# A change to a kernel

A Trainium2 kernel in raw Bass. Each change is traced through the code before it is run; then its result is given, and at the end why.

## The inputs

From the reference program:

~~~python
D_MODEL = 1024
BATCH = 1
SEQ = 512
DEPTH = 1
DEC_BATCH = 8
DEC_SEQ = 16
PAST_LEN = 512
CHUNK = 64
QBLOCK = 128
DA_HEADS = 4
DA_DV = D_MODEL // 2 // DA_HEADS
DA_DH = DA_DV // 2
DA_QK = DA_HEADS * 2 * DA_DH
DA_WIDTH = DA_HEADS * DA_DV
GDN_HEADS = 4
GDN_DV = D_MODEL // 2 // GDN_HEADS
GDN_DK = GDN_DV
GDN_WIDTH = GDN_HEADS * GDN_DV
GDN_QKV = GDN_HEADS * (2 * GDN_DK + GDN_DV)
CONV_W = 4
IN_COLS = 2 * DA_QK + DA_WIDTH + GDN_QKV + 2 * GDN_HEADS + GDN_WIDTH
MIX_WIDTH = DA_WIDTH + GDN_WIDTH
X_HEADS = 4
X_DH = D_MODEL // X_HEADS
N_MEM = 256
N_GROUPS = 4
E_PER_GROUP = 8
N_EXPERTS = N_GROUPS * E_PER_GROUP
TOP_K = 2
D_EXPERT = 256
NORM_EPS = 1e-6
NEG_INF = -1e30
kernel_name = 'hybrid_diffattn_gdn_hmoe_stream_step'
~~~

The reference program's inputs, by name, type and shape:

~~~text
x_prompt: float32 [1, 512, 1024]
x_sample: float32 [8, 16, 1024]
cache_diff_k: float32 [1, 8, 512, 4, 128]
cache_diff_v: float32 [1, 8, 512, 4, 128]
state_gdn_conv: float32 [1, 8, 3, 1536]
state_gdn: float32 [1, 8, 4, 128, 128]
cache_mem_k: float32 [1, 8, 256, 4, 256]
cache_mem_v: float32 [1, 8, 256, 4, 256]
mem_prompt: float32 [1, 256, 1024]
g_mix: float32 [1, 1024]
w_in: float32 [1, 1024, 3592]
lam_q1: float32 [1, 64]
lam_k1: float32 [1, 64]
lam_q2: float32 [1, 64]
lam_k2: float32 [1, 64]
g_subln: float32 [1, 128]
conv_w: float32 [1, 4, 1536]
a_log: float32 [1, 4]
dt_bias: float32 [1, 4]
g_gdn_out: float32 [1, 128]
w_out: float32 [1, 1024, 1024]
g_cross: float32 [1, 1024]
g_mem: float32 [1, 1024]
w_ck: float32 [1, 1024, 1024]
w_cv: float32 [1, 1024, 1024]
w_cq: float32 [1, 1024, 1024]
w_co: float32 [1, 1024, 1024]
g_ffn: float32 [1, 1024]
w_grp: float32 [1, 1024, 4]
b_grp: float32 [1, 4]
w_rt: float32 [1, 1024, 32]
b_rt: float32 [1, 32]
w_gate: float32 [1, 32, 1024, 256]
w_up: float32 [1, 32, 1024, 256]
w_down: float32 [1, 32, 256, 1024]
g_final: float32 [1024]
~~~

## The kernel

This version passes the check below. Parts that the changes do not touch are left out, as marked.

~~~python
from contextlib import ExitStack
import numpy as np
import concourse.bass as bass
from concourse import mybir
F32 = mybir.dt.float32
U32 = mybir.dt.uint32
ALU = mybir.AluOpType
ACT = mybir.ActivationFunctionType
AX = mybir.AxisListType
P = 128
D = 1024
KC = D // P
NT = 5
NTP = 4
SEQ = 512
NB = 8
TB = 16
PAST = 512
H = 4
MEM = 256
CONV = 4
# ... lines 22 to 29 left out
EPS = 1e-6
BIG = 1.0e30
LAM_INIT = 0.8 - 0.6
GW = 3 + SEQ + NB * (TB + 3)
GS = 3 + SEQ
def constant_columns():
    p = np.arange(P)[:, None]
    f = np.arange(P)[None, :]
# ... lines 38 to 43 stand in the diff
    cols["low_p"] = np.where(f < p, 0.0, -BIG)
    cols["low_s"] = np.where((f < p) & same, 0.0, -BIG)
    cols["up_p"] = np.where(f >= p, 0.0, -BIG)
    cols["up_s"] = np.where((f >= p) & same, 0.0, -BIG)
# ... lines 48 to 50 left out
    cols["stream_off"] = np.repeat(np.where(np.arange(NB)[:, None] == f // TB, 0.0, -BIG).reshape(1, -1), P, 0)
    cols["stream_row"] = (p // TB == np.arange(NB)[None, :]) * 1.0
    row = np.arange(P)
    h, m, q = row // 32, (row // 16) % 2, row % 16
    cols["pick"] = (h * 16 + q)[:, None] == np.arange(64)[None, :]
    cols["map0"] = (m == 0)[:, None]
    cols["map1"] = (m == 1)[:, None]
# ... lines 58 to 64 stand in the diff
    cols["iota32"] = np.repeat(np.arange(NE)[None] * 1.0, P, 0)
    cols["block"] = np.repeat(np.arange(BLKPAD + 1)[None] * 1.0, P, 0)
    cols["pair"] = p + P * np.arange(TOPK * NT)[None, :] + 1
    cols["slot0"] = np.repeat(CAP * np.arange(NBLK)[None] * 1.0, P, 0)
    cols["iota_cap"] = np.repeat(np.arange(CAP)[None] * 1.0, P, 0)
    slot = np.arange(CAP)[:, None] + CAP * np.arange(NBLK)[None]
# ... lines 71 to 78 left out
NCONST = _at
class Steps:
    def __init__(self, sem, name, names):
        self.groups = []
        self.of = {}
        for i, group in enumerate(names.split("|")):
            group = group.split()
            self.groups.append([sem(f"{name}{i or ''}"), len(group), 0])
# ... lines 87 to 89 left out
    def arm(self, eng):
        for sem, n, _ in self.groups:
            eng.sem_inc(sem, 2 * n)
    def __getitem__(self, name):
        return self.groups[self.of[name][0]][0]
    def after(self, it, name):
        i, k = self.of[name]
        n = self.groups[i][1]
        return it * n + (k + 1 + 2 * n)
    def step(self, name):
        i, k = self.of[name]
        group = self.groups[i]
        assert group[2] % group[1] == k, (name, k, group)
        group[2] += 1
        return group[0]
def weight_jobs():
# ... lines 106 to 111 left out
    mix = [("mix", t, n) for n in range(2) for t in range(NT)]
    memory = [("mk", t, n) for n in range(2) for t in range(2)] + [("mv", t, n) for n in range(2) for t in range(2)]
    return {"project": project, "mix": mix, "memory": memory, "cq": wide("cq", KC),
            "co": [("co", t, n) for n in range(2) for t in range(NTP)] + [("co", NTP, n) for n in range(2)]}
JOBS = weight_jobs()
ORDER = [job for group in ("project", "mix", "memory", "cq", "co") for job in JOBS[group]]
JOB_BANK = [n % (2 if job[0] in ("conv", "gz", "gab") else 4) for n, job in enumerate(ORDER)]
def bank_before(n):
    return max((m for m in range(n) if JOB_BANK[m] == JOB_BANK[n]), default=None)
# ... lines 121 to 129 stand in the diff
    ["dq", "dk", "dv", "conv0", "conv1", "conv2", "gz"] + [f"da{b}" for b in range(NB)]
    + ["mix0", "mix1", "mk0", "mk1", "mv0", "mv1", "cq0", "cq1"] + [f"x{b}" for b in range(NB)]
):
    UNIT[_u] = _n
WSLOT = 6 * D
def unit_of(job):
    what, a, b = job
    if what == "conv":
        return UNIT[f"conv{a // 4}"]
    if what in ("mix", "mk", "mv"):
# ... lines 140 to 142 left out
    return None if what in ("gab", "co") else UNIT[what]
# ... lines 144 to 149 left out
def build_encoder_step(nc, a):
    ctx = ExitStack()
    with ctx:
        def sb(name, shape, dt=F32):
            return ctx.enter_context(nc.sbuf_tensor("sb_" + name, shape, dt))
        def sem(name):
            return ctx.enter_context(nc.semaphore(name))
        def steps(name, names):
            return Steps(sem, name, names)
        const = sb("const", [P, NCONST])
        x_buf = sb("x", [P, NT * D])
        x = x_buf[:, :].rearrange("p (t d) -> p t d", t=NT)
        act_a = sb("act_a", [P, KC, NT * P])
        act_b = sb("act_b", [P, KC * NT * P])
        attn = sb("attn", [P, 3 * NT * 512])
        conv = sb("conv", [P, 12 * GW])
        gz = sb("gz", [P, NT, 512])
        W = sb("W", [P, 2, WSLOT])
        scr = sb("scr", [P, 3, D])
        small = sb("small", [P, 768])
        gains = sb("gains", [P, 4, KC])
# ... lines 171 to 173 left out
        def C(name, h=None):
            at, n = CONST_AT[name]
            v = const[:, at:at + n]
            return v if h is None else v.unsqueeze(1).to_broadcast([P, h, n])
        free = [0]
        def little(n):
            free[0] += n
            assert free[0] <= 768
            return small[:, free[0] - n:free[0]]
        ident = C("ident")
        dq = attn[:, 0:2560].rearrange("p (h t) -> p h t", h=H)
        dk = attn[:, 2560:5120].rearrange("p (h t) -> p h t", h=H)
        dv = attn[:, 5120:7680].rearrange("p (t c) -> p t c", t=NT)
        dk_tok = act_b[:, 0:2560].rearrange("p (t c) -> p t c", t=NT)
        cv = conv[:, :].rearrange("p (m c) -> p m c", m=12)
# ... lines 189 to 194 stand in the diff
        s_w = [sem(f"w_loaded{k}") for k in range(2)]
        s_kv = [sem(f"kv_loaded{k}") for k in range(2)]
        s_hist = sem("conv_history_loaded")
        s_job = sem("jobs_computed")
        s_taken = {"act": sem("jobs_taken_by_act"), "dve": sem("jobs_taken_by_dve")}
        s_out = sem("outputs_stored")
        n_out = [0]
        def taken(n):
            return s_taken[evacuator(n)]
        def taken_count(n):
            return TAKEN[evacuator(n)][n]
        def all_taken(eng, last):
            for e in ("act", "dve"):
                if TAKEN[e][last]:
# ... lines 209 to 265 stand in the diff
            return W[:, n % 2, 0:4096].rearrange("p (c n) -> p c n", c=KC)
        spare = [W[:, 0, 4096:], W[:, 1, 4096:]]
        s_co = [sem(f"w_co_loaded{n}") for n in range(2)]
        def co_chunk(n, c):
            return spare[c // 4][:, 512 * (c % 4):512 * (c % 4) + 512] if n == 0 else conv[:, 512 * c:512 * c + 512]
        def run_jobs(pe, names, src, between=None, only=None):
            at = -1
            for n, job in enumerate(ORDER):
                what, ja, jb = job
# ... lines 275 to 278 left out
                if what == "co" and ja == NTP:
                    pe.wait_ge(xs_act["o"], xs_act.after(NB - 1, "o"))
# ... lines 281 to 286 left out
                if m is not None:
                    pe.wait_ge(taken(m), taken_count(m))
# ... lines 289 to 312 left out
        def take_jobs(me, eng, names, dst, between=None, only=None):
            at = -1
            for n, job in enumerate(ORDER):
                if job[0] not in names or evacuator(n) != me or (only is not None and n not in only):
                    continue
                at += 1
                if between is not None:
                    between(at)
                eng.wait_ge(s_job, n + 1)
                for i, (o, b, scale) in enumerate(dst(job, bank[JOB_BANK[n]])):
                    if job[0] in ("mix", "co"):
                        ins = nc.vector.tensor_tensor(o, b, o, ALU.add)
                    elif me == "act":
                        ins = nc.scalar.mul(o, b, scale) if scale != 1.0 else nc.scalar.copy(o, b)
                    elif scale != 1.0:
                        ins = nc.vector.tensor_scalar(o, b, scale, None, ALU.mult)
                    else:
                        ins = nc.vector.tensor_copy(o, b)
                ins.then_inc(s_taken[me], 1)
        def project_dst(job, b):
            what, ja, jb = job
# ... lines 334 to 379 left out
        s_small = sem("small_loaded")
# ... lines 381 to 391 left out
        N_SMALL = 16 * (4 + 2 + 2 + CONV + 1)
# ... lines 393 to 395 left out
        def prep_dve_a(dve):
            p_dve.arm(dve)
            dve.wait_ge(s_small, N_SMALL)
            dve.wait_ge(s_const, 16)
            l4 = lam4.rearrange("p (a b c) -> p a b c", a=2, b=2)
            nc.vector.tensor_tensor(l4[:, :, 0, :], l4[:, :, 0, :], l4[:, :, 1, :], ALU.mult).then_inc(p_dve.step("lam0"), 1)
            dve.wait_ge(p_dve["lam0"], p_dve.after(0, "lam0"))
            nc.vector.tensor_reduce(lamp, l4[:, :, 0, :], AX.X, ALU.add).then_inc(p_dve.step("lam1"), 1)
            dve.wait_ge(p_act["lam"], p_act.after(0, "lam"))
            nc.vector.scalar_tensor_tensor(nlam, lame[:, 1:2], -LAM_INIT, lame[:, 0:1], ALU.add, ALU.subtract).then_inc(p_dve.step("nlam"), 1)
            dve.wait_ge(p_dve["nlam"], p_dve.after(0, "nlam"))
            nc.vector.tensor_tensor(row_sign, C("map1"), nlam, ALU.mult).then_inc(p_dve.step("sign"), 1)
            dve.wait_ge(p_dve["sign"], p_dve.after(0, "sign"))
            nc.vector.tensor_tensor(row_sign, row_sign, C("map0"), ALU.add).then_inc(p_dve.step("sign2"), 1)
            nc.vector.tensor_scalar(gdn_g[:, 0:128], gdn_g[:, 0:128], 1.0 - LAM_INIT, None, ALU.mult).then_inc(p_dve.step("gsub"), 1)
            dve.wait_ge(p_pe["hist"], p_pe.after(0, "hist"))
            for b in range(NB):
                ins = nc.vector.tensor_copy(cv[:, :, GS + 19 * b:GS + 19 * b + 3],
                                            bank[7][:, 0:288].rearrange("p (m r) -> p m r", m=12)[:, :, 3 * b:3 * b + 3])
            ins.then_inc(p_dve.step("hist"), 1)
# ... lines 416 to 419 left out
            nc.scalar.activation(nexp_a, alog, ACT.Exp).then_inc(p_act.step("ea"), 1)
        def prep_pe_a(pe):
# ... lines 422 to 427 stand in the diff
        def prep_pe_b(pe):
            for t in range(NT):
                pe.wait_ge(taken(ORDER.index(("dk", t, 0))), taken_count(ORDER.index(("dk", t, 0))))
                if t >= 2:
                    pe.wait_ge(p_dve[f"kT{t - 2}"], p_dve.after(0, f"kT{t - 2}"))
                else:
                    pe.wait_ge(n_dve["mix"][f"ev{NT - 1}b"], n_dve["mix"].after(0, f"ev{NT - 1}b"))
# ... lines 435 to 446 left out
        def turn_k_dve(dve):
            for t in range(NT):
                dve.wait_ge(p_pe[f"kT{t}"], p_pe.after(0, f"kT{t}"))
                nc.vector.tensor_copy(dk[:, :, t * P:(t + 1) * P], quarters(bank[4 + t % 2])).then_inc(p_dve.step(f"kT{t}"), 1)
# ... lines 451 to 607 left out
        def head_norm_dve(dve, s, s_act, s_pool, t, b, gain, osq, on, part=None):
            if part != 1:
                dve.wait_ge(s_act["sq"], s_act.after(t, "sq"))
                nc.vector.tensor_reduce(oss, h4(osq), AX.X, ALU.add).then_inc(s.step("ss"), 1)
# ... lines 612 to 618 left out
            nc.gpsimd.tensor_scalar(oss, oss, 1.0 / P, EPS, ALU.mult, ALU.add).then_inc(s.step("ms"), 1)
            pool.wait_ge(s["ms"], s.after(t, "ms"))
            nc.gpsimd.tensor_tensor(oss, oss, C("minus_half")[:, 0:4], ALU.pow).then_inc(s.step("rn"), 1)
        def da_act(act):
# ... lines 623 to 625 left out
            for u in range(UN + 2):
# ... lines 627 to 629 left out
                if u < UN:
# ... lines 631 to 633 left out
                    for m in range(2):
                        nc.scalar.activation(prob[q][:, m, 0:n], bank[2 + m][:, 0:n], ACT.Exp, bias=nmax[q][:, m:m + 1],
                                             accum_out=psum_p[q][:, m:m + 1]).then_inc(d_act.step(f"p{m}"), 1)
# ... lines 637 to 688 left out
        def streams_sync(sp, first_unit, ck, cvv, s_pe):
            def one(b, k):
# ... lines 691 to 695 left out
                def src(c):
                    v = c[0][b] if isinstance(b, int) else c[0][bass.ds(b, 1)].rearrange("o t h c -> (o t) h c")
                    return v.rearrange("(t p) h c -> p t (h c)", p=P)
# ... lines 699 to 745 left out
        def das_act_stage(act, b, stage):
# ... lines 747 to 749 left out
            elif stage == 4:
                act.wait_ge(das_dve["mxm"], das_dve.after(b, "mxm"))
                nc.scalar.activation(s_P[:, 0:512], bank[7][:, :], ACT.Exp, bias=s_mx[:, 0:1],
                                     accum_out=s_sum[:, 0:1]).then_inc(das_act.step("p"), 1)
                nc.scalar.activation(s_P[:, 512:640], s_sn, ACT.Exp, bias=s_mx[:, 0:1],
                                     accum_out=s_sum[:, 1:2]).then_inc(das_act.step("pn"), 1)
# ... lines 756 to 843 left out
        stage = attn[:, 0:1536].rearrange("p (m t) -> p m t", m=12)
# ... lines 845 to 980 left out
        def gdn_act_tile(act, t, sample, side):
            s, sp_, sd, spo = (gs_act, gs_pe, gs_dve, gs_pool) if sample else (g_act, g_pe, g_dve, g_pool)
            if sample:
                for i in range(3):
                    src = cv[:, 4 * i:4 * i + 4, GS:GW].rearrange("p m (b c) -> p m b c", b=NB)[:, :, :, 0:TB]
# ... lines 986 to 988 left out
                nc.scalar.copy(stage[:, :, :], cv[:, :, tile_cols(t)]).then_inc(s.step("stage"), 1)
# ... lines 990 to 1033 left out
            dst = act_a[:, 4:8, SEQ:] if sample else act_a[:, 4:8, tile_cols(t)]
# ... lines 1035 to 1047 left out
                    nc.gpsimd.tensor_tensor(rqk, rqk, C("minus_half"), ALU.pow).then_inc(s.step("rn"), 1)
# ... lines 1049 to 1052 left out
                    nc.gpsimd.tensor_tensor(goss, goss, C("minus_half")[:, 0:4], ALU.pow).then_inc(s.step("orn"), 1)
# ... lines 1054 to 1078 left out
            nc.vector.tensor_reduce(rqk, gsq2.rearrange("p (h c) -> p h c", h=8), AX.X, ALU.add).then_inc(s.step("ss"), 1)
# ... lines 1080 to 1156 left out
        def gdn_dve_states(dve):
# ... lines 1158 to 1163 left out
            for h in range(H):
# ... lines 1165 to 1174 left out
                tt(vM, over(vnew), C("stream_row").unsqueeze(2).to_broadcast([P, NB, P]), ALU.mult).then_inc(gh_dve.step("vM"), 1)
# ... lines 1176 to 1193 left out
        mem_rows = act_b[:, 2048:4096].rearrange("p (t d) -> p t d", t=2)
        mem_act = act_b[:, 0:2048].rearrange("p (c t) -> p c t", c=KC)
        mk_tok = conv[:, 0:2048].rearrange("p (t d) -> p t d", t=2)
        mkT = conv[:, 2048:4096].rearrange("p (c m) -> p c m", c=KC)
        mv = conv[:, 4096:6144].rearrange("p (t d) -> p t d", t=2)
        m_pe = steps("mem_pe", "t0 t1 t2 t3")
        m_dve = steps("mem_dve", "t0 t1 t2 t3")
        s_mem = sem("memory_rows_loaded")
        s_xback = sem("x_reloaded")
        def mem_turn_pe(pe):
# ... lines 1204 to 1210 stand in the diff
                    c, m = 2 * g + i // 2, i % 2
                    mm = nc.tensor.transpose(quarters(bank[4 + g % 2])[:, i, :], mk_tok[:, m, c * P:(c + 1) * P], ident)
# ... lines 1213 to 1226 left out
        def xp_pe(pe):
# ... lines 1228 to 1230 left out
            pe.wait_ge(n_dve["cross"][f"ev{NT - 1}b"], n_dve["cross"].after(0, f"ev{NT - 1}b"))
# ... lines 1232 to 1297 left out
        xs_act = steps("x_stream_act", "f0 f2 p pv o")
# ... lines 1299 to 1303 left out
        def xs_pe_stage(pe, b, k, stage):
            kk, vv = kv_slot(UNIT["x0"], k, True)
            if stage < 4:
                f = stage
                if f == 0:
                    pe.wait_ge(s_kv[k], (b - k) * 16 + 32 + 32 * (NB // 2))
                    pe.wait_ge(xs_act["o"], xs_act.after(b - 1, "o"))
                elif f % 2:
                    pe.wait_ge(xs_act[f"f{f - 1}"], xs_act.after(b, f"f{f - 1}"))
                else:
                    pe.wait_ge(xs_dve[f"f{f - 1}"], xs_dve.after(b, f"f{f - 1}"))
                for i in range(4):
                    src = kk[:, i % 2, (2 * f + i // 2) * P:(2 * f + i // 2 + 1) * P]
                    mm = nc.tensor.transpose(quarters(bank[6])[:, i, :], src, ident)
                mm.then_inc(xs_pe.step(f"f{f}"), 1)
            elif stage == 4:
                pe.wait_ge(xs_dve["f3"], xs_dve.after(b, "f3"))
                pe.wait_ge(xs_act["f2"], xs_act.after(b, "f2"))
                for c in range(2):
                    for h in range(H):
                        mm = nc.tensor.matmul(bank[7][32 * h:32 * h + 32, 0:MEM], c_q[:, 2 * h + c, :], c_KT[:, 2 * h + c, :],
                                              start=c == 0, stop=c == 1, skip_group_check=True)
                mm.then_inc(xs_pe.step("sc"), 1)
            elif stage == 5:
                pe.wait_ge(xs_dve["pn"], xs_dve.after(b, "pn"))
                for m in range(2):
                    mm = nc.tensor.transpose(bank[6][:, m * P:(m + 1) * P], c_P[:, m * P:(m + 1) * P], ident)
                mm.then_inc(xs_pe.step("pT"), 1)
            elif stage == 6:
                pe.wait_ge(xs_dve["pT"], xs_dve.after(b, "pT"))
                for m in range(2):
                    for h in range(H):
                        mm = nc.tensor.matmul(bank[7][32 * h:32 * h + 32, 0:MEM], c_aT[:, m * P + 32 * h:m * P + 32 * h + 32],
                                              vv[:, m, MEM * h:MEM * h + MEM], start=m == 0, stop=m == 1, skip_group_check=True)
                mm.then_inc(xs_pe.step("pv"), 1)
            else:
                pe.wait_ge(xs_act["pv"], xs_act.after(b, "pv"))
                for e in range(2):
                    mm = nc.tensor.transpose(bank[6][:, e * P:(e + 1) * P], c_o[:, e * P:(e + 1) * P], ident)
                mm.then_inc(xs_pe.step("oT"), 1)
        def xs_act_stage(act, b, stage):
            if stage in (0, 2):
                act.wait_ge(xs_pe[f"f{stage}"], xs_pe.after(b, f"f{stage}"))
                nc.scalar.copy(c_KT[:, 2 * stage:2 * stage + 2, :],
                               bank[6][:, :].rearrange("p (c m) -> p c m", c=2)).then_inc(xs_act.step(f"f{stage}"), 1)
            elif stage == 4:
                act.wait_ge(xs_dve["mx"], xs_dve.after(b, "mx"))
                nc.scalar.activation(c_P, bank[7][:, 0:MEM], ACT.Exp, bias=c_mx, accum_out=c_sum).then_inc(xs_act.step("p"), 1)
            elif stage == 6:
                act.wait_ge(xs_pe["pv"], xs_pe.after(b, "pv"))
                nc.scalar.copy(c_o, bank[7][:, 0:MEM]).then_inc(xs_act.step("pv"), 1)
            elif stage == 7:
                act.wait_ge(xs_pe["oT"], xs_pe.after(b, "oT"))
                src = bank[6][:, 0:2 * P].rearrange("p (e h t) -> p e h t", e=2, h=H)
                dst = act_a[:, :, SEQ + b * TB:SEQ + (b + 1) * TB].rearrange("p (h e) t -> p e h t", h=H)
                for e in range(2):
                    ins = nc.scalar.copy(dst[:, e, :, :], src[:, e, :, 0:TB])
                ins.then_inc(xs_act.step("o"), 1)
        def xs_dve_stage(dve, b, stage):
            if stage == 0:
                dve.wait_ge(xs_pe["sc"], xs_pe.after(b - 1, "sc"))
                nc.vector.tensor_copy(c_q[:, :, 0:TB], xq[:, :, SEQ + b * TB:SEQ + (b + 1) * TB]).then_inc(xs_dve.step("q"), 1)
            elif stage in (1, 3):
                dve.wait_ge(xs_pe[f"f{stage}"], xs_pe.after(b, f"f{stage}"))
                nc.vector.tensor_copy(c_KT[:, 2 * stage:2 * stage + 2, :],
                                      bank[6][:, :].rearrange("p (c m) -> p c m", c=2)).then_inc(xs_dve.step(f"f{stage}"), 1)
            elif stage == 4:
                dve.wait_ge(xs_pe["sc"], xs_pe.after(b, "sc"))
                nc.vector.tensor_reduce(c_mx, bank[7][:, 0:MEM], AX.X, ALU.max, negate=True).then_inc(xs_dve.step("mx"), 1)
            elif stage == 5:
                dve.wait_ge(xs_act["p"], xs_act.after(b, "p"))
                nc.vector.reciprocal(c_sum, c_sum).then_inc(xs_dve.step("r"), 1)
                dve.wait_ge(xs_dve["r"], xs_dve.after(b, "r"))
                nc.vector.tensor_scalar(c_P, c_P, c_sum, None, ALU.mult).then_inc(xs_dve.step("pn"), 1)
# ... lines 1378 to 1384 stand in the diff
        at_r = [0]
        def rs(*shape):
            n = int(np.prod(shape))
# ... lines 1388 to 1424 left out
        s_rows = [sem(f"rows_stored{k}") for k in range(2)]
# ... lines 1426 to 1454 left out
        def route_dve(dve):
# ... lines 1456 to 1571 left out
            tt(in_block, in_block, C("pair").unsqueeze(2).to_broadcast([P, 2 * NT, NBLK]), ALU.mult).then_inc(r_dve.step("pairs"), 1)
# ... lines 1573 to 1577 left out
            tt(ov, ov, C("empty")[r_], ALU.mult).then_inc(r_dve.step("e1"), 1)
# ... lines 1579 to 1590 left out
            nc.vector.tensor_copy(token_all[r_, 0:NBLK], tf).then_inc(r_dve.step("token"), 1)
            dve.wait_ge(r_dve["token"], r_dve.after(0, "token"))
# ... lines 1593 to 1605 stand in the diff
        xgT = [act_b[:, 640 * i:640 * i + 640].rearrange("p (c s) -> p c s", c=KC) for i in range(2)]
# ... lines 1607 to 1612 left out
        s_ew = [sem(f"expert_loaded{k}") for k in range(2)]
        s_xg = [sem(f"tokens_gathered{k}") for k in range(2)]
        s_go = sem("indirect_dma_may_go")
# ... lines 1616 to 1684 left out
        def moe_act(act):
# ... lines 1686 to 1691 left out
            with act.Fori(0, n) as i:
                for k in range(2):
# ... lines 1694 to 1698 left out
                    act.wait_ge(s_rows[k], i * 16 + H_ROWS[k])
                    nc.scalar.copy(yb[k][0:CAP, 0:512], bank[4][0:CAP, :]).then_inc(e_act.step("y0"), 1)
        def moe_dve(dve):
# ... lines 1702 to 1713 left out
            with dve.Fori(0, n) as i:
                for k in range(2):
# ... lines 1716 to 1721 left out
                    dve.wait_ge(s_rows[k], i * 16 + H_ROWS[k])
# ... lines 1723 to 1726 left out
        back = [Wf[:, 1024 * i:1024 * i + 1024] for i in range(2 * NT)]
# ... lines 1728 to 1733 stand in the diff
        f_pool = steps("final_pool", "ms rn")
        s_store = [sem(f"y_stored{i}") for i in range(2)]
        def final_pool(pool):
            n = rounds(pool)
            for k in range(2):
                pool.wait_ge(s_rows[k], n * 16 + H_ROWS[k])
# ... lines 1740 to 1743 left out
            for i in range(2 * NT):
# ... lines 1745 to 1753 stand in the diff
                for k, w in ((0, w1), (1, w2)):
# ... lines 1755 to 1757 left out
            f2_dve.arm(dve)
            dve.wait_ge(f_pool["rn"], f_pool.after(0, "rn"))
            dve.wait_ge(s_gfin, 16)
# ... lines 1761 to 1774 stand in the diff
            sp.wait_ge(e_pe["d1"], e_pe.after(2 * n - 1, "d1"))
            sp.dma_start(gfin_row, a["g_final"].partition_broadcast(P)).then_inc(s_gfin, 16)
            for t in range(NT):
                sp.wait_ge(f2_dve["y"], f2_dve.after(t, "y"))
                dst = a["y_prompt"][0][t * P:(t + 1) * P, :] if t < NTP else a["y_sample"].rearrange("b t d -> (b t) d")
                sp.dma_start(dst, scr[:, t % 2, :]).then_inc(s_store[t % 2], 16)
            sp.wait_ge(s_store[0], 16 * 3)
            sp.wait_ge(s_store[1], 16 * 2)
        def store(eng, dst, src):
            n_out[0] += 16
            eng.dma_start(dst, src).then_inc(s_out, 16)
# ... lines 1786 to 1789 left out
        def rest_dst(job, b):
            what, ja, jb = job
            if what in ("mix", "co"):
                return [(x[:, ja, 512 * jb:512 * jb + 512], b[:, :], 1.0)]
            if what == "cq":
                n = 512 if jb == 0 else P
                return [(xq[:, ja, 512 * jb:512 * jb + n], b[:, 0:n], 1.0 / 16)]
# ... lines 1797 to 1803 stand in the diff
            for i, n in enumerate(("g_mix", "g_mem", "g_cross", "g_ffn")):
# ... lines 1805 to 1810 stand in the diff
            for i in range(3):
                load_weight(sp, f"conv{i}", w_in, cols(3 + i))
            load_weight(sp, "gz", w_in, slice(3080, 3592))
            for t in range(NT):
                for what, src, out in (("dk", dk_tok, "new_diff_k"), ("dv", dv, "new_diff_v")):
                    sp.wait_ge(taken(ORDER.index((what, t, 0))), taken_count(ORDER.index((what, t, 0))))
                    dst = (a[out + "_p"][0, 0].rearrange("t h c -> t (h c)")[t * P:(t + 1) * P] if t < NTP
# ... lines 1818 to 1825 left out
            sp.wait_ge(das_pe["sc"], das_pe.after(NB - 1, "sc"))
            for h in range(H):
                sp.dma_start(states[:, h, :, :], a["state_gdn"][0].rearrange("b h k v -> h k b v")[h]).then_inc(s_state, 16)
            sp.wait_ge(gs_act["mix"], gs_act.after(0, "mix"))
# ... lines 1830 to 1838 left out
            sp.dma_start(mem_rows[:, :, :], a["mem_prompt"][0].rearrange("(t p) d -> p t d", p=P)).then_inc(s_mem, 16)
# ... lines 1840 to 1842 left out
            sp.dma_start(gffn_row, a["g_ffn"][0].partition_broadcast(P)).then_inc(s_route, 16)
# ... lines 1844 to 1859 left out
            sp.dma_start(conv[:, 0:4096].rearrange("p (c n) -> p c n", n=512), w_co[:, :, cols(1)]).then_inc(s_co[1], 16)
            streams_sync(sp, UNIT["x0"], a["cache_mem_k"], a["cache_mem_v"], xs_pe)
            moe_sync(sp)
            final_sync(sp)
# ... lines 1864 to 1874 stand in the diff
            pe.wait_ge(o_act["mix"], o_act.after(NTP - 1, "mix"))
            pe.wait_ge(das_copy["v"], das_copy.after(0, "v"))
            gdn_pe_prompt(pe)
# ... lines 1878 to 1907 stand in the diff
            act.wait_ge(s_out, 16 * (2 * NT + 2))
            act.wait_ge(d_pe["pv"], d_pe.after(UN - 1, "pv"))
            act.wait_ge(o_pe["oT"], o_pe.after(NTP - 1, "oT"))
            act.wait_ge(das_copy["v"], das_copy.after(0, "v"))
# ... lines 1912 to 1939 stand in the diff
            prep_dve_b(dve)
# ... lines 1941 to 1944 left out
            gdn_dve(dve)
# ... lines 1946 to 1978 stand in the diff
SCRATCH = {"h_rows": ((NT * P, D), F32), "pair_rows": ((NPAIR + 2 * CAP, D), F32)}
OUTPUTS = [
    ("y_prompt", (1, SEQ, D)), ("y_sample", (NB, TB, D)),
# ... lines 1982 to 1996 left out
    for name, value in arrays.items():
# ... lines 1998 to 2005 left out
~~~

## The check

Each version is built for the chip and then run in the instruction-level simulator with its race detector on. The run must end, and the outputs must be finite and agree with the reference within bounds. A version can fail by a data race, a semaphore race, a deadlock, NaN or inf, wrong values, a read of memory that it has not written, or a refusal by the build. The simulator fills memory that was never written with NaN and refuses most reads of bytes that still belong to an earlier tile. The race detector takes semaphore waits and drains, with what follows from them, as order. Queue order serves between TensorE's matmuls and transposes, except in the row-tile case below; on another engine it does not order a compute instruction's write after an earlier compute instruction's read, whatever the distance. It also counts as data races, when nothing orders them, two engines on one PSUM bank and 32-partition quadrant, reads included; two matmuls from different row tiles of one tiling mode into one bank and quadrant; and two Pool instructions in which different Q7 cores both read or both write the same 16 partitions, the cores being counted from each operand's start partition. A wait on an engine's compute instruction covers its earlier compute instructions. Most reads of SBUF or PSUM bytes last written under another tensor's name are refused, padding included.

## Change 1, to the kernel above

~~~diff
--- before.py
+++ after.py
@@ -38,6 +38,7 @@
     same = p // TB == f // TB
     cols = {}
     cols["ident"] = (p == f) * 1.0
+    cols["minus_half"] = np.full((P, 8), -0.5)
     cols["ones"] = np.ones((P, P))
     cols["cum_p"] = (p <= f) * 1.0
     cols["cum_s"] = ((p <= f) & same) * 1.0
@@ -58,7 +59,6 @@
     cols["capacities"] = np.repeat(CAP * np.arange(NT * P // CAP)[None] * 1.0, P, 0)
     cols["minus_one"] = np.full((P, 1), -1.0)
     cols["eps"] = np.full((P, 1), EPS)
-    cols["minus_half"] = np.full((P, 8), -0.5)
     cols["qk_scale"] = np.repeat(np.array([[P] * 4 + [1.0] * 4]), P, 0)
     cols["iota8"] = np.repeat(np.arange(8.0)[None], P, 0)
     cols["group"] = np.repeat((np.arange(NE) // EPG)[None] * 1.0, P, 0)
@@ -121,9 +121,8 @@
 def evacuator(n):
     return "dve" if ORDER[n][0] in ("mix", "co") or n % 2 else "act"
 TAKEN = {e: np.cumsum([evacuator(n) == e for n in range(len(ORDER))]).tolist() for e in ("act", "dve")}
-FIRST_OF = {}
-for _n, _job in enumerate(ORDER):
-    FIRST_OF.setdefault(_job[0], _n)
+MEM_JOBS = [n for n, job in enumerate(ORDER) if job[0] in ("mk", "mv")]
+CO_JOBS = [n for n, job in enumerate(ORDER) if job[0] == "co"]
 LAST_OF = {job[0]: n for n, job in enumerate(ORDER)}
 UNIT = {}
 for _n, _u in enumerate(
@@ -189,6 +188,7 @@
         bank = [ctx.enter_context(nc.psum_tensor(f"bank{i}", [P, 512], F32)) for i in range(8)]
         def quarters(b):
             return b[:, :].rearrange("p (h c) -> p h c", h=4)
+        s_ident = sem("identity_loaded")
         s_const = sem("const_loaded")
         s_gain = sem("gains_loaded")
         s_x = [sem(f"x_loaded{t}") for t in range(NT)]
@@ -209,57 +209,72 @@
                     eng.wait_ge(s_taken[e], TAKEN[e][last])
         NORMS = {"mix": NT, "mem": 2, "cross": NT, "ffn": NT}
         n_act = {k: steps(f"norm_{k}_act", " ".join(f"sq{t}" for t in range(n))) for k, n in NORMS.items()}
-        n_pool = {k: steps(f"norm_{k}_pool", "ms rstd " + " ".join(f"g{t}" for t in range(n) if k == "ffn"))
-                  for k, n in NORMS.items()}
+        n_pool = {k: steps(f"norm_{k}_pool", " ".join(
+            f"ms{t} rn{t}" + (f" g{t - 1}" if k == "ffn" and t >= 1 else "") for t in range(n)) + (f" g{n - 1}" if k == "ffn" else ""))
+            for k, n in NORMS.items()}
         n_dve = {k: steps(f"norm_{k}_dve", " ".join(
             f"xn{t}" + ("" if t == 0 else f" ev{t - 1}a ev{t - 1}b") for t in range(n)) + f" ev{n - 1}a ev{n - 1}b")
             for k, n in NORMS.items()}
         n_pe = {k: steps(f"norm_{k}_pe", " ".join(f"tr{t}a tr{t}b" for t in range(n))) for k, n in NORMS.items()}
-        ss = little(8)
-        rstd = little(8)
-        def norm_act(act, k, src, ready):
+        ssq = {k: little(n) for k, n in NORMS.items()}
+        rstd = {k: little(n) for k, n in NORMS.items()}
+        def norm_act_tile(act, k, t, src, sem_, value):
             s = n_act[k]
-            s.arm(act)
-            for t in range(NORMS[k]):
-                act.wait_ge(*ready(t))
-                nc.scalar.activation(scr[:, 2, :], src(t), ACT.Square, accum_out=ss[:, t:t + 1]).then_inc(s.step(f"sq{t}"), 1)
-                act.wait_ge(s[f"sq{t}"], s.after(0, f"sq{t}"))
-        def norm_pool(pool, k):
-            s, n = n_pool[k], NORMS[k]
-            s.arm(pool)
-            pool.wait_ge(n_act[k][f"sq{n - 1}"], n_act[k].after(0, f"sq{n - 1}"))
-            nc.gpsimd.tensor_scalar(rstd[:, 0:n], ss[:, 0:n], 1.0 / D, EPS, ALU.mult, ALU.add).then_inc(s.step("ms"), 1)
-            pool.wait_ge(s["ms"], s.after(0, "ms"))
-            nc.gpsimd.tensor_tensor(rstd[:, 0:n], rstd[:, 0:n], C("minus_half")[:, 0:n], ALU.pow).then_inc(s.step("rstd"), 1)
+            if t == 0:
+                s.arm(act)
+            act.wait_ge(sem_, value)
+            if t:
+                act.wait_ge(s[f"sq{t - 1}"], s.after(0, f"sq{t - 1}"))
+            elif k == "cross":
+                act.wait_ge(n_act["mem"]["sq1"], n_act["mem"].after(0, "sq1"))
+            nc.scalar.activation(scr[:, 2, :], src, ACT.Square, accum_out=ssq[k][:, t:t + 1]).then_inc(s.step(f"sq{t}"), 1)
+        def norm_pool_tile(pool, k, t):
+            s = n_pool[k]
+            if t == 0:
+                s.arm(pool)
+            pool.wait_ge(n_act[k][f"sq{t}"], n_act[k].after(0, f"sq{t}"))
+            c = slice(t, t + 1)
+            nc.gpsimd.tensor_scalar(rstd[k][:, c], ssq[k][:, c], 1.0 / D, EPS, ALU.mult, ALU.add).then_inc(s.step(f"ms{t}"), 1)
+            pool.wait_ge(s[f"ms{t}"], s.after(0, f"ms{t}"))
+            nc.gpsimd.tensor_tensor(rstd[k][:, c], rstd[k][:, c], C("minus_half")[:, 0:1], ALU.pow).then_inc(s.step(f"rn{t}"), 1)
+        def norm_dve_rows(dve, k, t, src):
+            s = n_dve[k]
+            if t == 0:
+                s.arm(dve)
+            dve.wait_ge(n_pool[k][f"rn{t}"], n_pool[k].after(0, f"rn{t}"))
+            if t >= 2:
+                dve.wait_ge(n_pe[k][f"tr{t - 2}b"], n_pe[k].after(0, f"tr{t - 2}b"))
+                if k == "ffn":
+                    dve.wait_ge(n_pool[k][f"g{t - 2}"], n_pool[k].after(0, f"g{t - 2}"))
+            elif k == "cross":
+                dve.wait_ge(n_pe["mem"]["tr1b"], n_pe["mem"].after(0, "tr1b"))
+            nc.vector.tensor_scalar(scr[:, t % 2, :], src, rstd[k][:, t:t + 1], None, ALU.mult).then_inc(s.step(f"xn{t}"), 1)
+        def norm_dve_out(dve, k, t, gain, dst):
+            for i, ab in enumerate("ab"):
+                dve.wait_ge(n_pe[k][f"tr{t}{ab}"], n_pe[k].after(0, f"tr{t}{ab}"))
+                o = dst[:, 4 * i:4 * i + 4, t * P:(t + 1) * P]
+                g = gain[:, 4 * i:4 * i + 4].unsqueeze(2).to_broadcast([P, 4, P])
+                nc.vector.tensor_tensor(o, quarters(bank[4 + 2 * (t % 2) + i]), g, ALU.mult).then_inc(n_dve[k].step(f"ev{t}{ab}"), 1)
+        def norm_pe_tile(pe, k, t):
+            s = n_pe[k]
+            if t == 0:
+                s.arm(pe)
+            pe.wait_ge(n_dve[k][f"xn{t}"], n_dve[k].after(0, f"xn{t}"))
+            for i, ab in enumerate("ab"):
+                if t >= 2:
+                    pe.wait_ge(n_dve[k][f"ev{t - 2}{ab}"], n_dve[k].after(0, f"ev{t - 2}{ab}"))
+                elif k == "cross":
+                    pe.wait_ge(n_dve["mem"]["ev1b"], n_dve["mem"].after(0, "ev1b"))
+                for c in range(4):
+                    q = 4 * i + c
+                    mm = nc.tensor.transpose(quarters(bank[4 + 2 * (t % 2) + i])[:, c, :], scr[:, t % 2, q * P:(q + 1) * P], ident)
+                mm.then_inc(s.step(f"tr{t}{ab}"), 1)
         def norm_dve(dve, k, src, gain, dst):
-            s, n = n_dve[k], NORMS[k]
-            s.arm(dve)
-            dve.wait_ge(n_pool[k]["rstd"], n_pool[k].after(0, "rstd"))
-            for t in range(n + 1):
-                if t < n:
-                    if t >= 2:
-                        dve.wait_ge(n_pe[k][f"tr{t - 2}b"], n_pe[k].after(0, f"tr{t - 2}b"))
-                        if k == "ffn":
-                            dve.wait_ge(n_pool[k][f"g{t - 2}"], n_pool[k].after(0, f"g{t - 2}"))
-                    nc.vector.tensor_scalar(scr[:, t % 2, :], src(t), rstd[:, t:t + 1], None, ALU.mult).then_inc(s.step(f"xn{t}"), 1)
+            for t in range(NORMS[k] + 1):
+                if t < NORMS[k]:
+                    norm_dve_rows(dve, k, t, src(t))
                 if t >= 1:
-                    for i, ab in enumerate("ab"):
-                        dve.wait_ge(n_pe[k][f"tr{t - 1}{ab}"], n_pe[k].after(0, f"tr{t - 1}{ab}"))
-                        o = dst[:, 4 * i:4 * i + 4, (t - 1) * P:t * P]
-                        g = gain[:, 4 * i:4 * i + 4].unsqueeze(2).to_broadcast([P, 4, P])
-                        nc.vector.tensor_tensor(o, quarters(bank[4 + 2 * ((t - 1) % 2) + i]), g, ALU.mult).then_inc(s.step(f"ev{t - 1}{ab}"), 1)
-        def norm_pe(pe, k):
-            s = n_pe[k]
-            s.arm(pe)
-            for t in range(NORMS[k]):
-                pe.wait_ge(n_dve[k][f"xn{t}"], n_dve[k].after(0, f"xn{t}"))
-                for i, ab in enumerate("ab"):
-                    if t >= 2:
-                        pe.wait_ge(n_dve[k][f"ev{t - 2}{ab}"], n_dve[k].after(0, f"ev{t - 2}{ab}"))
-                    for c in range(4):
-                        q = 4 * i + c
-                        mm = nc.tensor.transpose(quarters(bank[4 + 2 * (t % 2) + i])[:, c, :], scr[:, t % 2, q * P:(q + 1) * P], ident)
-                    mm.then_inc(s.step(f"tr{t}{ab}"), 1)
+                    norm_dve_out(dve, k, t - 1, gain, dst)
         def x_tile(t):
             return x[:, t, :]
         def slot(n):
@@ -422,6 +437,7 @@
             p_pe.arm(pe)
             pe.wait_ge(s_const, 16)
             pe.wait_ge(s_hist, 16)
+            pe.wait_ge(n_dve["mix"][f"ev{NT - 1}b"], n_dve["mix"].after(0, f"ev{NT - 1}b"))
             for m in range(12):
                 mm = nc.tensor.transpose(bank[7][:, 24 * m:24 * m + 24], hist[:, m * P:(m + 1) * P], ident[0:24, 0:24])
             mm.then_inc(p_pe.step("hist"), 1)
@@ -1204,7 +1220,7 @@
             m_pe.arm(pe)
             all_taken(pe, LAST_OF["mk"])
             for g in range(4):
-                pe.wait_ge(n_dve["mem"]["ev1b"], n_dve["mem"].after(0, "ev1b"))
+                pe.wait_ge(n_dve["cross"][f"ev{NT - 1}b"], n_dve["cross"].after(0, f"ev{NT - 1}b"))
                 if g >= 2:
                     pe.wait_ge(m_dve[f"t{g - 2}"], m_dve.after(0, f"t{g - 2}"))
                 for i in range(4):
@@ -1378,7 +1394,7 @@
             elif stage == 6:
                 dve.wait_ge(xs_pe["pT"], xs_pe.after(b, "pT"))
                 nc.vector.tensor_copy(c_aT, bank[6][:, 0:MEM]).then_inc(xs_dve.step("pT"), 1)
-        h_row = conv[:, 0:5 * D].rearrange("p (t d) -> p t d", t=NT)
+        h_row = conv[:, 4 * D:6 * D].rearrange("p (t d) -> p t d", t=2)
         gffn_row = conv[:, 6144:7168]
         w_route = conv[:, 7168:7168 + 36 * KC].rearrange("p (c n) -> p c n", c=KC)
         b_route = conv[:, 7456:7492]
@@ -1593,13 +1609,17 @@
         def ffn_rows_pool(pool):
             s = n_pool["ffn"]
             pool.wait_ge(s_route, 64)
-            pool.wait_ge(xs_act["o"], xs_act.after(NB - 1, "o"))
-            for t in range(NT):
-                pool.wait_ge(n_dve["ffn"][f"xn{t}"], n_dve["ffn"].after(0, f"xn{t}"))
-                nc.gpsimd.tensor_tensor(h_row[:, t, :], scr[:, t % 2, :], gffn_row, ALU.mult).then_inc(s.step(f"g{t}"), 1)
-            for t in range(NT):
-                pool.wait_ge(s[f"g{t}"], s.after(0, f"g{t}"))
-                pool.dma_start(a["h_rows"][t * P:(t + 1) * P, :], h_row[:, t, :]).then_inc(s_rows[t % 2], 16)
+            for u in range(NT + 1):
+                if u < NT:
+                    norm_pool_tile(pool, "ffn", u)
+                if u >= 1:
+                    t = u - 1
+                    pool.wait_ge(n_dve["ffn"][f"xn{t}"], n_dve["ffn"].after(0, f"xn{t}"))
+                    if t >= 2:
+                        pool.wait_ge(s_rows[t % 2], 16 * (t // 2))
+                    nc.gpsimd.tensor_tensor(h_row[:, t % 2, :], scr[:, t % 2, :], gffn_row, ALU.mult).then_inc(s.step(f"g{t}"), 1)
+                    pool.wait_ge(s[f"g{t}"], s.after(0, f"g{t}"))
+                    pool.dma_start(a["h_rows"][t * P:(t + 1) * P, :], h_row[:, t % 2, :]).then_inc(s_rows[t % 2], 16)
             for k in range(2):
                 pool.wait_ge(s_rows[k], H_ROWS[k])
         xg = [act_a[:, :, :].rearrange("p c t -> p (c t)")[:, 1024 * i:1024 * i + 1024] for i in range(2)]
@@ -1728,6 +1748,7 @@
         gfin_row = Wf[:, 10240:11264]
         s_back = [sem(f"rows_back{i}") for i in range(2 * NT)]
         s_gfin = sem("g_final_loaded")
+        ss_f, rstd_f = little(NT), little(NT)
         f_dve = steps("final_dve", "x1 x2")
         f2_dve = steps("final_norm_dve", "xn y")
         f_act = steps("final_act", "sq")
@@ -1745,9 +1766,9 @@
                 pool.dma_start(back[i], a["pair_rows"][i * P:(i + 1) * P, :]).then_inc(s_back[i], 16)
             f_pool.arm(pool)
             pool.wait_ge(f_act["sq"], f_act.after(NT - 1, "sq"))
-            nc.gpsimd.tensor_scalar(rstd[:, 0:NT], ss[:, 0:NT], 1.0 / D, EPS, ALU.mult, ALU.add).then_inc(f_pool.step("ms"), 1)
+            nc.gpsimd.tensor_scalar(rstd_f[:, 0:NT], ss_f[:, 0:NT], 1.0 / D, EPS, ALU.mult, ALU.add).then_inc(f_pool.step("ms"), 1)
             pool.wait_ge(f_pool["ms"], f_pool.after(0, "ms"))
-            nc.gpsimd.tensor_tensor(rstd[:, 0:NT], rstd[:, 0:NT], C("minus_half")[:, 0:NT], ALU.pow).then_inc(f_pool.step("rn"), 1)
+            nc.gpsimd.tensor_tensor(rstd_f[:, 0:NT], rstd_f[:, 0:NT], C("minus_half")[:, 0:NT], ALU.pow).then_inc(f_pool.step("rn"), 1)
         def final_dve(dve):
             f_dve.arm(dve)
             for t in range(NT):
@@ -1761,14 +1782,14 @@
             for t in range(NT):
                 if t >= 2:
                     dve.wait_ge(s_store[t % 2], 16 * (t // 2))
-                nc.vector.tensor_scalar(scr[:, t % 2, :], x[:, t, :], rstd[:, t:t + 1], None, ALU.mult).then_inc(f2_dve.step("xn"), 1)
+                nc.vector.tensor_scalar(scr[:, t % 2, :], x[:, t, :], rstd_f[:, t:t + 1], None, ALU.mult).then_inc(f2_dve.step("xn"), 1)
                 dve.wait_ge(f2_dve["xn"], f2_dve.after(t, "xn"))
                 nc.vector.tensor_tensor(scr[:, t % 2, :], scr[:, t % 2, :], gfin_row, ALU.mult).then_inc(f2_dve.step("y"), 1)
         def final_act(act):
             f_act.arm(act)
             for t in range(NT):
                 act.wait_ge(f_dve["x2"], f_dve.after(t, "x2"))
-                nc.scalar.activation(scr[:, 2, :], x[:, t, :], ACT.Square, accum_out=ss[:, t:t + 1]).then_inc(f_act.step("sq"), 1)
+                nc.scalar.activation(scr[:, 2, :], x[:, t, :], ACT.Square, accum_out=ss_f[:, t:t + 1]).then_inc(f_act.step("sq"), 1)
                 act.wait_ge(f_act["sq"], f_act.after(t, "sq"))
         def final_sync(sp):
             n = rounds(sp)
@@ -1797,7 +1818,7 @@
             return [((mk_tok if what == "mk" else mv)[:, ja, 512 * jb:512 * jb + 512], b[:, :], 1.0)]
         @block.sync
         def _(sp):
-            sp.dma_start(const[:, :], a["const"]).then_inc(s_const, 16)
+            sp.dma_start(const[:, 0:P + 8], a["const"][:, 0:P + 8]).then_inc(s_ident, 16)
             for t in range(NTP):
                 sp.dma_start(x[:, t, :], a["x_prompt"][0][t * P:(t + 1) * P, :]).then_inc(s_x[t], 16)
             sp.dma_start(x[:, 4, :], a["x_sample"].rearrange("b t d -> (b t) d")).then_inc(s_x[4], 16)
@@ -1805,6 +1826,7 @@
                 sp.dma_start(gains[:, i, :], a[n][0].rearrange("(c p) -> p c", p=P), allow_slow_non_contiguous=True).then_inc(s_gain, 16)
             load_weight(sp, "dq", w_in, cols(0))
             load_weight(sp, "dk", w_in, cols(1))
+            sp.dma_start(const[:, P + 8:], a["const"][:, P + 8:]).then_inc(s_const, 16)
             sp.dma_start(hist, a["state_gdn_conv"][0].rearrange("b j c -> (b j) c")).then_inc(s_hist, 16)
             prep_sync_load(sp)
             load_weight(sp, "dv", w_in, cols(2))
@@ -1864,11 +1886,13 @@
             sp.wait_ge(s_out, n_out[0])
         @block.tensor
         def _(pe):
+            pe.wait_ge(s_ident, 16)
+            for t in range(NT):
+                norm_pe_tile(pe, "mix", t)
+            pe.wait_ge(n_dve["mix"][f"ev{NT - 1}b"], n_dve["mix"].after(0, f"ev{NT - 1}b"))
+            run_jobs(pe, ("dq", "dk", "dv"), act_a)
+            pe.wait_ge(s_small, N_SMALL)
             prep_pe_a(pe)
-            norm_pe(pe, "mix")
-            pe.wait_ge(n_dve["mix"][f"ev{NT - 1}b"], n_dve["mix"].after(0, f"ev{NT - 1}b"))
-            pe.wait_ge(s_small, N_SMALL)
-            run_jobs(pe, ("dq", "dk", "dv"), act_a)
             prep_pe_b(pe)
             da_pe(pe)
             tails_pe(pe)
@@ -1878,30 +1902,35 @@
             gdn_pe_sample(pe)
             pe.wait_ge(gs_act["mix"], gs_act.after(0, "mix"))
             run_jobs(pe, ("mix",), act_a)
-            norm_pe(pe, "mem")
+            for t in range(2):
+                norm_pe_tile(pe, "mem", t)
             pe.wait_ge(n_dve["mem"]["ev1b"], n_dve["mem"].after(0, "ev1b"))
-            run_jobs(pe, ("mk", "mv"), mem_act)
+            for i in range(len(MEM_JOBS)):
+                run_jobs(pe, ("mk", "mv"), mem_act, None, MEM_JOBS[i:i + 1])
+                if i < NT:
+                    norm_pe_tile(pe, "cross", i)
             mem_turn_pe(pe)
-            norm_pe(pe, "cross")
             pe.wait_ge(n_dve["cross"][f"ev{NT - 1}b"], n_dve["cross"].after(0, f"ev{NT - 1}b"))
             run_jobs(pe, ("cq",), act_a)
             xp_pe(pe)
             pe.wait_ge(x_act["o0"], x_act.after(NTP - 1, "o0"))
             pe.wait_ge(x_dve["o1"], x_dve.after(NTP - 1, "o1"))
             xs_pe.arm(pe)
-            def stream(job, c):
-                if job < NB:
-                    xs_pe_stage(pe, job, job % 2, c)
-            run_jobs(pe, ("co",), act_a, stream)
-            norm_pe(pe, "ffn")
+            for i, n in enumerate(CO_JOBS):
+                between = (lambda job, c: xs_pe_stage(pe, i, i % 2, c)) if i < NB else None
+                run_jobs(pe, ("co",), act_a, between, [n])
+                if i >= NB:
+                    for t in range(2 * (i - NB), 2 * (i - NB) + 2):
+                        norm_pe_tile(pe, "ffn", t)
+            norm_pe_tile(pe, "ffn", NT - 1)
             route_pe(pe)
             moe_pe(pe)
         @block.scalar
         def _(act):
+            for t in range(NT):
+                norm_act_tile(act, "mix", t, x_tile(t), s_x[t], 16)
+            take_jobs("act", act, ("dq", "dk", "dv"), project_dst)
             prep_act_a(act)
-            act.wait_ge(s_const, 16)
-            norm_act(act, "mix", x_tile, lambda t: (s_x[t], 16))
-            take_jobs("act", act, ("dq", "dk", "dv"), project_dst)
             act.wait_ge(n_dve["mix"][f"xn{NT - 1}"], n_dve["mix"].after(0, f"xn{NT - 1}"))
             da_act(act)
             prep_act_b(act)
@@ -1912,28 +1941,35 @@
             gate_act(act)
             act.wait_ge(c_act["gz"], c_act.after(0, "gz"))
             gdn_act(act)
-            norm_act(act, "mem", lambda t: mem_rows[:, t, :], lambda t: (s_mem, 16))
+            for t in range(2):
+                norm_act_tile(act, "mem", t, mem_rows[:, t, :], s_mem, 16)
+            def x_sum(what, t):
+                return ORDER.index((what, t, 1))
+            for t in range(NT):
+                n = x_sum("mix", t)
+                norm_act_tile(act, "cross", t, x_tile(t), taken(n), taken_count(n))
             take_jobs("act", act, ("mk", "mv"), rest_dst)
-            def x_sum(what, t):
-                n = ORDER.index((what, t, 1))
-                return taken(n), taken_count(n)
-            norm_act(act, "cross", x_tile, lambda t: x_sum("mix", t))
             take_jobs("act", act, ("cq",), rest_dst)
             xp_act(act)
             xs_act.arm(act)
             for b in range(NB):
                 for stage in range(STAGES):
                     xs_act_stage(act, b, stage)
-            norm_act(act, "ffn", x_tile, lambda t: x_sum("co", t))
+                if b >= 5:
+                    n = x_sum("co", b - 5)
+                    norm_act_tile(act, "ffn", b - 5, x_tile(b - 5), taken(n), taken_count(n))
+            for t in (3, 4):
+                n = x_sum("co", t)
+                norm_act_tile(act, "ffn", t, x_tile(t), taken(n), taken_count(n))
             route_act(act)
             moe_act(act)
             final_act(act)
         @block.vector
         def _(dve):
-            prep_dve_a(dve)
             dve.wait_ge(s_gain, 64)
             norm_dve(dve, "mix", x_tile, gains[:, 0, :], act_a)
             take_jobs("dve", dve, ("dq", "dk", "dv"), project_dst)
+            prep_dve_a(dve)
             turn_k_dve(dve)
             da_dve(dve)
             das_start(dve)
@@ -1946,33 +1982,48 @@
             dve.wait_ge(s_xback, 16 * NT)
             take_jobs("dve", dve, ("mix",), rest_dst)
             norm_dve(dve, "mem", lambda t: mem_rows[:, t, :], gains[:, 1, :], mem_act)
-            take_jobs("dve", dve, ("mk", "mv"), rest_dst)
+            norm_dve_rows(dve, "cross", 0, x_tile(0))
+            for i in range(len(MEM_JOBS)):
+                if i + 1 < NT:
+                    norm_dve_rows(dve, "cross", i + 1, x_tile(i + 1))
+                take_jobs("dve", dve, ("mk", "mv"), rest_dst, None, MEM_JOBS[i:i + 1])
+                if i < NT:
+                    norm_dve_out(dve, "cross", i, gains[:, 2, :], act_a)
             mem_turn_dve(dve)
-            norm_dve(dve, "cross", x_tile, gains[:, 2, :], act_a)
             take_jobs("dve", dve, ("cq",), rest_dst)
             xp_dve(dve)
             xs_dve.arm(dve)
             xs_zero.arm(dve)
             nc.vector.memset(c_q, 0.0).then_inc(xs_zero.step("q"), 1)
             dve.wait_ge(xs_zero["q"], xs_zero.after(0, "q"))
-            def stream(job):
-                if job < NB:
+            for i, n in enumerate(CO_JOBS):
+                if i < NB:
                     for stage in range(STAGES):
-                        xs_dve_stage(dve, job, stage)
-            take_jobs("dve", dve, ("co",), rest_dst, stream)
-            norm_dve(dve, "ffn", x_tile, gains[:, 3, :], act_a)
+                        xs_dve_stage(dve, i, stage)
+                take_jobs("dve", dve, ("co",), rest_dst, None, [n])
+                if i == NB - 1:
+                    for t in range(2):
+                        norm_dve_rows(dve, "ffn", t, x_tile(t))
+                if i >= NB:
+                    for t in range(2 * (i - NB), 2 * (i - NB) + 2):
+                        norm_dve_out(dve, "ffn", t, gains[:, 3, :], act_a)
+                        if t + 2 < NT:
+                            norm_dve_rows(dve, "ffn", t + 2, x_tile(t + 2))
+            norm_dve_out(dve, "ffn", NT - 1, gains[:, 3, :], act_a)
             route_dve(dve)
             moe_dve(dve)
             final_dve(dve)
         @block.gpsimd
         def _(pool):
             prep_pool_a(pool)
-            norm_pool(pool, "mix")
+            pool.wait_ge(s_ident, 16)
+            for t in range(NT):
+                norm_pool_tile(pool, "mix", t)
             da_pool(pool)
             gdn_pool(pool)
-            norm_pool(pool, "mem")
-            norm_pool(pool, "cross")
-            norm_pool(pool, "ffn")
+            for k in ("mem", "cross"):
+                for t in range(NORMS[k]):
+                    norm_pool_tile(pool, k, t)
             ffn_rows_pool(pool)
             moe_pool(pool)
             final_pool(pool)
~~~

### Trace

1. The diff, hunk by hunk.
- Constants: `minus_half` (8 columns) moves directly behind `ident` (128 columns).
- `FIRST_OF` goes; `MEM_JOBS` and `CO_JOBS` arrive.
- New semaphore `s_ident`.
- Norm helpers become per-tile: `ssq[k]`, `rstd[k]` in `small`, `scr[:, 0..2]`, banks 4 to 7, new `n_pool` names.
- `prep_pe_a` waits for mix `ev4b` before using bank 7; `mem_turn_pe` waits for cross `ev4b`.
- `h_row` shrinks to two slots at conv 4096:6144; `ffn_rows_pool` is pipelined.
- The final norm gets `ss_f`, `rstd_f`.
- SP loads const in two parts.
- PE, Act, DVE and Pool bodies: prep runs after the q/k/v jobs, cross norm interleaves with mk/mv, ffn norm with co.

2. Are the early constant reads covered? `const[:, 0:P + 8]` is columns 0 to 135: ident 0:128, minus_half 128:136. PE waits `s_ident` before its first transpose, and Pool waits for it before `norm_pool_tile`. The second DMA writes columns 136 onward, disjoint bytes. Mix norm on DVE reads gains, behind `s_gain`, and no constants. Both `prep_dve_a` and `prep_pe_a` still wait `s_const`. Act lost its own wait, but its prep comes ahead of `da_act`. The start of `prep_act_a` is left out, yet lam needs `lam1`, which DVE produces after `s_const`. The printed readers are covered.

3. Can moving prep close a cycle? Mix norm: Act sq0 needs only `s_x[0]`; Pool rn0 needs sq0 and `s_ident`; DVE xn0 needs rn0 and gains; PE tr0 needs xn0. Then jobs dq, dk, dv run on all three engines. Only afterwards DVE waits `p_act["lam"]` and `p_pe["hist"]`, both reached by Act and PE after the same jobs. The const, hist and small loads are issued before `dv`. `prep_pool_a` stands before the mix norm with its body left out, so nothing is concluded about it.

4. Does bank 7 collide? The hist transposes write bank 7 after mix `ev4b`, so the norm readers of 6 and 7 are finished. DVE copies it out in `prep_dve_a`, before `turn_k_dve`. `prep_pe_b` uses banks 4 and 5 (`turn_k_dve` reads `bank[4 + t % 2]`). A PE wait on any kT step also covers the earlier hist copy. The placement of `hist` itself is left out.

5. Do step names match execution? For ffn, `n_pool` reads ms0 rn0 ms1 rn1 g0 ms2 rn2 g1 ms3 rn3 g2 ms4 rn4 g3 g4. The loop gives u=0: ms0 rn0; u=1: ms1 rn1 g0; u=4: ms4 rn4 g3; u=5: g4. These agree. For `n_dve["ffn"]` the names are xn0 xn1 ev0a ev0b xn2 ev1a ev1b xn3 ev2a ev2b xn4 ev3a ev3b ev4a ev4b. Trips: i=7 xn0 xn1; i=8 ev0 xn2 ev1 xn3; i=9 ev2 xn4 ev3; then ev4. Cross gives xn0, then xn1 ev0, xn2 ev1, up to xn4 ev3, ev4. The assertion in `step` holds.

6. Is `scr[:, 2, :]` rewritten without order? Tile t waits sq(t-1), so the last square of a group has no wait of its own. Cross tile 0 waits mem sq1. After mix, Act waits xn4, which follows rn4 and sq4. Before ffn, the cq jobs required cross ev4b, which follows sq4. Each `ssq` column is written once, and the separate arrays remove the sharing between mem and cross. The added `small` use is 34 + 10 - 16 = 28 floats, too small a growth for a sum.

7. Cross norm among the memory jobs. DVE xn0 writes `scr[:, 0]` after mem tr1b. xn1 writes slot 1 under the same order; xn2 waits tr0b. PE cross tile 0 uses banks 4 and 5, tile 1 banks 6 and 7, both behind mem ev1b; tile 2 waits ev0. Jobs mk/mv use banks 0 to 3. Is x complete? Each cross sq waits `taken(n)` for mix (t, n=1); rn and xn follow it, so DVE's own adds are also ordered by a semaphore. The last writers of `act_a`, ev0 to ev4, wait for PE transposes issued after the mix jobs; MATMULs complete in program order by the Trainium skill's TensorE page, so the old readers are finished.

8. Does that interleave block? PE i=0: job 0, tile 0. DVE: xn0, xn1, take job 0 if its own, ev0, xn2, and so on. Act issues all five cross squares before taking mk/mv; those need only mix sums already taken, so its takes then free the banks. Trip i=3 issues xn4, needing tr2b from PE's trip 2. Trips 5 to 7 hold only jobs. `mem_turn_pe` waits cross ev4b before reusing banks 4 and 5. No cycle.

9. ffn norm among co jobs. CO_JOBS is (0..3,0), (0..3,1), (4,0), (4,1), ten jobs. Act after b=5 waits the sum of (0,1), index 4, which DVE takes before its b=5 stages. After b=6 it needs index 5, after b=7 index 6; sq3 needs index 7 and sq4 index 9. DVE reaches xn0 and xn1 after index 7, and Pool gives rn0 and rn1 without needing xn1. At i=8 DVE's xn2 needs g0, xn3 needs g1 and rn3. Pool reaches g1 at u=2 and rn3 at u=3. At i=9 xn4 needs g2 and rn4; g2 precedes rn4 in Pool's program and waits for xn2 and for `s_rows[0]` >= 16. sq4 needs job 9's take, ahead of xn4. No cycle.

10. Do banks 6 and 7 meet the cross stream? Its last act read of bank 6 is step `o` for b=7. PE's job 8 has ja=4 and passes `pe.wait_ge(xs_act["o"], xs_act.after(NB - 1, "o"))` before the ffn transposes. Bank 7's earlier readers lie behind that chain. Banks 4 and 5 were released by the `x_act` and `x_dve` waits before co. ffn ev0 writes act_a 0:128; jobs (0,0) and (0,1) completed before tr0. Job 9 reads columns 512:640, and ev4 follows tr4 behind it. The placement of `c_KT`, `c_P` and the other stream buffers is left out.

11. `h_row` without the old wait on `o`. The co weights for n=1 occupy conv 0:4096. The new slots are 4096:5120 and 5120:6144, exactly `mv`. xp_pe, whose body is partly left out, reads it and runs before the co jobs; g0 waits xn0, taken after co index 7, so those reads are complete. `gffn_row` starts at 6144. Slot reuse: t=2 waits s_rows[0] >= 16, t=3 s_rows[1] >= 16, t=4 s_rows[0] >= 32. Each value is the full total of all DMAs then issued on that semaphore, so the Trainium skill's DMA warning about partial completions filling a count does not bite.

12. Pool now waits `s_route` 64 before rn0. The printed `gffn_row` load precedes the streams in SP's program. Some of the four loads are left out, but the printed one needs no ffn result. xn reuse of scr waits for both tr(t-2)b and g(t-2).

13. Final norm: `ss_f` is written by final_act before Pool reads it behind sq; `rstd_f` is read behind rn. The co lambda uses i while `run_jobs` runs, so it binds the current trip.

14. Weighing. No printed line gives a race, a cycle or a miscount. The riskiest new access is g0's write into conv 4096:5120 while co is still in progress; the xn0 wait plus the disjoint 0:4096 weights close it. Residual risk lies in overlays left out (`hist`, stream buffers) and in `prep_pool_a`. The forecast is a pass.

Verdict before the run: it passes the check (chance of passing: 73 in 100).

### Result

The version passed the check.

## Why change 1 passed

A near version failed with a data race:

~~~text
RaceCondition: Single-core race (core 0)
READ(sb_conv) without proper synchronization with prior op WRITE(sb_conv) which is Pool instruction #115, but this READ is only synchronized with Pool instructions through #114.
Prior Instruction I-5648 :  PL TensorTensor wait:S[norm_ffn_dve]>=31 out=[dt.float32@sb_conv_set:[[8004, 128], [1, 1024]]] in=[dt.float32@sb_scr_set:[[3072, 128], [1, 1024]], dt.float32@sb_conv_set+6144:[[8004, 128], [1, 1024]]] op=AluOpType.mult  update:S[norm_ffn_pool]++1
[cut]
~~~

From that version to this one:

~~~diff
--- before.py
+++ after.py
@@ -1395,5 +1395,5 @@
                 dve.wait_ge(xs_pe["pT"], xs_pe.after(b, "pT"))
                 nc.vector.tensor_copy(c_aT, bank[6][:, 0:MEM]).then_inc(xs_dve.step("pT"), 1)
-        h_row = conv[:, 0:5 * D].rearrange("p (t d) -> p t d", t=NT)
+        h_row = conv[:, 4 * D:6 * D].rearrange("p (t d) -> p t d", t=2)
         gffn_row = conv[:, 6144:7168]
         w_route = conv[:, 7168:7168 + 36 * KC].rearrange("p (c n) -> p c n", c=KC)
@@ -1616,7 +1616,9 @@
                     t = u - 1
                     pool.wait_ge(n_dve["ffn"][f"xn{t}"], n_dve["ffn"].after(0, f"xn{t}"))
-                    nc.gpsimd.tensor_tensor(h_row[:, t, :], scr[:, t % 2, :], gffn_row, ALU.mult).then_inc(s.step(f"g{t}"), 1)
+                    if t >= 2:
+                        pool.wait_ge(s_rows[t % 2], 16 * (t // 2))
+                    nc.gpsimd.tensor_tensor(h_row[:, t % 2, :], scr[:, t % 2, :], gffn_row, ALU.mult).then_inc(s.step(f"g{t}"), 1)
                     pool.wait_ge(s[f"g{t}"], s.after(0, f"g{t}"))
-                    pool.dma_start(a["h_rows"][t * P:(t + 1) * P, :], h_row[:, t, :]).then_inc(s_rows[t % 2], 16)
+                    pool.dma_start(a["h_rows"][t * P:(t + 1) * P, :], h_row[:, t % 2, :]).then_inc(s_rows[t % 2], 16)
             for k in range(2):
                 pool.wait_ge(s_rows[k], H_ROWS[k])
~~~

The easiest place to break is `g0`, the first ffn row product. The DVE now issues ffn `xn0` after `CO_JOBS[7]`, while `("co", 4, 0)` and `("co", 4, 1)` are still to be taken. The second reads its weights through `co_chunk`, `conv[:, 512 * c:512 * c + 512]`, that is columns 0:4096.

The near version kept `h_row = conv[:, 0:5 * D]`, so `g0` wrote 0:1024. The message shows this: output at `sb_conv` offset 0, 1024 wide, and `norm_ffn_dve >= 31`, which is 2·15 + 1, the count of `xn0`. The message does not name the reader; likely it is a PE matmul of `("co", 4, 1)`, which nothing makes wait for that Pool write.

`conv[:, 4 * D:6 * D]` moves the two slots to 4096:6144, clear of the weights and of `gffn_row` at 6144. Reuse by row tiles 2, 3 and 4 is held by `pool.wait_ge(s_rows[t % 2], 16 * (t // 2))`: 16, 16, 32, each the full total issued so far. In the kernel before the change, `norm_dve(dve, "ffn", ...)` followed all ten co takes, which protected the wide `h_row`. The deciding rule, from the message, is that a write and a read of the same bytes need synchronization; the overlap comes from the code.

The trace in hindsight. The forecast was right. Step 11 decided it, and step 14 named the same write and the line that closes it. Recounted: co has ten jobs, ffn `n_dve` has 15 names, the waits are 16, 16 and 32, and `small` grows by 34 + 10 - 16 = 28. Steps 3, 4, 10, 11 and 12 lean partly on left-out lines: `prep_pool_a`, the placement of `hist` and of the stream buffers, the body of `xp_pe`, and the other `s_route` loads. The pass settles those doubts for the simulator; behaviour on a chip is not run.

To carry over. When a norm is moved to overlap the last jobs of a matmul group, compare the column range of every scratch row it writes with the weights those remaining jobs still read, then check the reuse waits of any shrunken buffer.
